# A change to a kernel

A Trainium2 kernel in Tile for eight cores. Each change is traced through the code before it is run; then its result is given, and at the end why.

## The inputs

From the reference program:

~~~python
D_MODEL = 1024
BATCH = 1
SEQ = 2048
DEPTH = 2
DEC_BATCH = 1
DEC_SEQ = 512
PAST_LEN = 128
MIX_WIDTH = D_MODEL
POOL_WIDTH = MIX_WIDTH // 2
ATTN_WIDTH = MIX_WIDTH - POOL_WIDTH
POOL_WINDOWS = (2, 4, 8, 16)
N_POOL_GROUPS = len(POOL_WINDOWS)
POOL_GROUP_DIM = POOL_WIDTH // N_POOL_GROUPS
DIFF_HEAD_DIM = 64
N_HEADS = ATTN_WIDTH // (2 * DIFF_HEAD_DIM)
V_HEAD_DIM = 2 * DIFF_HEAD_DIM
ROPE_THETA = 10000.0
Q_BLOCK = 128
NORM_EPS = 1e-6
SUBLN_EPS = 1e-5
IN_WIDTH = 2 * POOL_WIDTH + 4 * ATTN_WIDTH
SPLIT_POINTS = (POOL_WIDTH, 2 * POOL_WIDTH, 2 * POOL_WIDTH + ATTN_WIDTH,
                2 * POOL_WIDTH + 2 * ATTN_WIDTH, 2 * POOL_WIDTH + 3 * ATTN_WIDTH)
kernel_name = "hybrid_pool_diffattn_encoder"
_drawn_inputs = setup_float32
def setup_float32(seed: int = 0) -> dict:
    key = jax.random.key(0)
    ks = jax.random.split(key, 14)
    f32 = jnp.float32
    return {
        "x_prompt": jax.random.normal(ks[0], (BATCH, SEQ, D_MODEL), f32),
        "x_sample": jax.random.normal(ks[1], (DEC_BATCH, DEC_SEQ, D_MODEL), f32),
        "pre_norm_g": 1.0 + 0.02 * jax.random.normal(ks[2], (DEPTH, D_MODEL), f32),
        "w_in": jax.random.normal(ks[3], (DEPTH, D_MODEL, IN_WIDTH), f32) * D_MODEL ** -0.5,
        "pool_w": jax.random.normal(ks[4], (DEPTH, N_POOL_GROUPS, POOL_GROUP_DIM, POOL_GROUP_DIM), f32) * POOL_GROUP_DIM ** -0.5,
        "pool_scale": 1.0 + 0.02 * jax.random.normal(ks[5], (DEPTH, POOL_WIDTH), f32),
        "lambda_q1": 0.1 * jax.random.normal(ks[6], (DEPTH, DIFF_HEAD_DIM), f32),
        "lambda_k1": 0.1 * jax.random.normal(ks[7], (DEPTH, DIFF_HEAD_DIM), f32),
        "lambda_q2": 0.1 * jax.random.normal(ks[8], (DEPTH, DIFF_HEAD_DIM), f32),
        "lambda_k2": 0.1 * jax.random.normal(ks[9], (DEPTH, DIFF_HEAD_DIM), f32),
        "subln_g": 1.0 + 0.02 * jax.random.normal(ks[10], (DEPTH, V_HEAD_DIM), f32),
        "w_out": jax.random.normal(ks[11], (DEPTH, MIX_WIDTH, D_MODEL), f32) * MIX_WIDTH ** -0.5,
        "post_norm_g": 1.0 + 0.02 * jax.random.normal(ks[12], (DEPTH, D_MODEL), f32),
    }
def setup_float32(seed=0):
    import zlib
    import numpy as np
    out = dict(_drawn_inputs(seed))
    spreads = {}
    factors = {'pool_scale': 3.444, 'lambda_q2': 2.851, 'subln_g': 3.72, 'post_norm_g': 2.752}
    for name, (base, spread) in spreads.items():
        noise = np.random.default_rng([zlib.crc32(name.encode()), seed]).standard_normal(out[name].shape)
        drawn = base * np.exp(spread * noise) if base else spread * noise
        out[name] = __import__('jax').numpy.asarray(drawn.astype(out[name].dtype))
    for name, factor in factors.items():
        out[name] = (out[name] * factor).astype(out[name].dtype)
    return out
def setup_inputs():
    return {k: jnp.asarray(v).astype(jnp.bfloat16) for k, v in setup_float32(0).items()}
~~~

## The kernel

This version passes the check below.

~~~python
import math
from collections import deque
import ml_dtypes
import numpy as np
import concourse.bass as bass
from concourse import mybir
F32 = mybir.dt.float32
BF16 = mybir.dt.bfloat16
I32 = mybir.dt.int32
ACT = mybir.ActivationFunctionType
ALU = mybir.AluOpType
AX = mybir.AxisListType
D = 1024
DEPTH = 2
H = 4
TP = 256
TS = 64
TOK = TP + TS
VW = 516
GROUPS = [list(range(8))]
ROWS = {0: 128, 1: 128, 2: 64}
ZLO, ZHI = 1e-26, 1e26
LN_EPS, SUB_EPS = 1e-6, 1e-5
def input_shard_spec():
    ranks = ("core_a", "core_b", "hbm")
    return {"x_prompt": (None, ranks, None), "x_sample": (None, ranks, None)}
def _tables():
    inv = (10000.0 ** (-np.arange(0, 64, 2, dtype=np.float32) / np.float32(64))).astype(np.float32)
    dims = np.arange(128) % 32
    cs = np.zeros((8, 128, 2, TOK), np.float32)
    cnt = np.zeros((8, 4, TOK), np.float32)
    for r in range(8):
        pos = np.concatenate([r * TP + np.arange(TP), r * TS + np.arange(TS)]).astype(np.float32)
        ang = inv[dims][:, None] * pos[None, :]
        cs[r, :, 0] = np.cos(ang)
        cs[r, :, 1] = np.sin(ang)
        for g in range(4):
            w = 2 << g
            for lo_, n, s, t0 in ((0, TP, 2048, r * TP), (TP, TS, 512, r * TS)):
                t = t0 + np.arange(n)
                lo = np.clip(t - w // 2, 0, s)
                hi = np.clip(t - w // 2 + w, 0, s)
                cnt[r, g, lo_:lo_ + n] = 1.0 / (hi - lo)
    rot = np.zeros((128, 128), np.float32)
    for m in range(128):
        if m % 64 < 32:
            rot[m + 32, m] = -1.0
        else:
            rot[m - 32, m] = 1.0
    blk = np.zeros((128, 2), np.float32)
    blk[:64, 0] = 1.0
    blk[64:, 1] = 1.0
    consts = np.concatenate([rot, np.eye(128, dtype=np.float32), blk], axis=1)
    return cs, cnt, consts
class _Kernel:
    CH = {"A": (128, 320), "B": (0, 128)}
    def __init__(self, tc, ins, outs):
        self.tc, self.nc, self.ins, self.outs = tc, tc.nc, ins, outs
        cs, cnt, cm = _tables()
        self.cs_d = self.nc.inline_tensor(cs)
        self.cnt_d = self.nc.inline_tensor(cnt.astype(ml_dtypes.bfloat16))
        self.cm_d = self.nc.inline_tensor(cm.astype(ml_dtypes.bfloat16))
    def load_consts(self):
        nc, ins, pool = self.nc, self.ins, self.const
        self.x = pool.tile([128, 3, D], BF16, name="x")
        nc.sync.dma_start(out=self.x[:, 1, :], in_=ins["x_prompt"][0, 128:256, :])
        nc.sync.dma_start(out=self.x[0:64, 2, :], in_=ins["x_sample"][0, :, :])
        nc.sync.dma_start(out=self.x[:, 0, :], in_=ins["x_prompt"][0, 0:128, :])
        rows = pool.tile([32, 128], BF16, name="rows")
        cb = pool.tile([128, 258], BF16, name="cb")
        nc.scalar.dma_start(out=cb[:], in_=self.cm_d[:, :])
        self.rot, self.ident = cb[:, 0:128], cb[:, 128:256]
        nc.scalar.dma_start(out=rows[0:16, :], in_=ins["pre_norm_g"].rearrange("l (a b) -> (l a) b", b=128))
        nc.scalar.dma_start(out=rows[16:24, :], in_=ins["pool_scale"].rearrange("l (a b) -> (l a) b", b=128))
        nc.scalar.dma_start(out=rows[24:26, :], in_=ins["subln_g"][:, :])
        self.w = {}
        self.load_w(0, ("k",))
        self.gpid = nc.gpsimd.partition_id()
        self.cs = pool.tile([128, 2, TOK], F32, name="cs")
        nc.gpsimd.dma_start(out=self.cs[:], in_=self.cs_d[bass.ds(self.gpid, 1), :, :, :].rearrange("o p a t -> p (o a) t"))
        self.load_w(0, ("v", "q", "u"))
        pg = self.ps_pj.tile([128, 32], BF16, name="pg", tag="pj")
        self.nhalf = pool.tile([128, 1], F32, name="nhalf")
        nc.vector.memset(self.nhalf[:], -0.5)
        self.qz = pool.tile([128, H, 2, TOK], BF16, name="qz")
        nc.vector.memset(self.qz[:], 0.0)
        self.vl = pool.tile([128, 3, VW], BF16, name="vl")
        nc.vector.memset(self.vl[:], 1.0)
        self.ea = pool.tile([128, 10, 128], BF16, name="ea")
        nc.vector.memset(self.ea[:], 0.0)
        self.rz = pool.tile([128, DEPTH, 3, H, 2], F32, name="rz")
        nc.vector.memset(self.rz[:], 1.0)
        warm = self.ps_av.tile([128, 512], F32, name="warm", tag="av")
        for i in range(10):
            nc.tensor.matmul(warm[:], self.qz[:, 0, 0, 0:128], self.qz[:, 0:4, 0, 0:128], start=True, stop=True)
        nc.tensor.transpose(pg[:, 0:26], rows[0:26, :], self.ident[0:26, 0:26])
        self.gv = pool.tile([128, 32], F32, name="gv")
        nc.vector.tensor_copy(self.gv[:, 0:26], pg[:, 0:26])
    def late_consts(self):
        nc, ins, pool = self.nc, self.ins, self.const
        lam4 = self.work.tile([128, 4, DEPTH * 64], BF16, name="lam4", tag="tt")
        for i, n in enumerate(("lambda_q1", "lambda_k1", "lambda_q2", "lambda_k2")):
            nc.sync.dma_start(out=lam4[:, i, :], in_=ins[n][:, :].rearrange("l d -> (l d)").partition_broadcast(128))
        self.cnt = pool.tile([128, 4, TOK], BF16, name="cnt")
        nc.gpsimd.dma_start(out=self.cnt[:], in_=self.cnt_d[bass.ds(self.gpid, 1), :, :].rearrange("o g t -> (o g t)").partition_broadcast(128))
        self.pw = pool.tile([128, DEPTH, 4, 128], BF16, name="pw")
        nc.sync.dma_start(out=self.pw[:], in_=ins["pool_w"].rearrange("l g c d -> c l g d"))
        self.load_postg(0)
        self.subg = pool.tile([128, DEPTH], F32, name="subg")
        prod = self.work.tile([128, 2, DEPTH, 64], F32, name="lprod", tag="tt")
        nc.vector.tensor_tensor(prod[:, 0], lam4[:, 0, :].rearrange("p (l d) -> p l d", l=DEPTH), lam4[:, 1, :].rearrange("p (l d) -> p l d", l=DEPTH), op=ALU.mult)
        nc.vector.tensor_tensor(prod[:, 1], lam4[:, 2, :].rearrange("p (l d) -> p l d", l=DEPTH), lam4[:, 3, :].rearrange("p (l d) -> p l d", l=DEPTH), op=ALU.mult)
        ls = pool.tile([128, 2, DEPTH], F32, name="ls")
        nc.vector.reduce_sum(ls[:], prod[:], axis=AX.X)
        le = pool.tile([128, 2, DEPTH], F32, name="le")
        nc.scalar.activation(le[:], ls[:], ACT.Exp)
        self.nlam = pool.tile([128, DEPTH], F32, name="nlam")
        nc.vector.tensor_tensor(self.nlam[:], le[:, 1], le[:, 0], op=ALU.subtract)
        for l in range(DEPTH):
            li = 0.8 - 0.6 * math.exp(-0.3 * l)
            nc.vector.tensor_scalar(self.nlam[:, l:l + 1], self.nlam[:, l:l + 1], -li, None, op0=ALU.add)
            nc.vector.tensor_scalar(self.subg[:, l:l + 1], self.gv[:, 24 + l:25 + l], 0.5 * (1.0 - li), None, op0=ALU.mult)
        self.pscale = pool.tile([128, DEPTH * 4], F32, name="pscale")
        nc.vector.tensor_scalar(self.pscale[:], self.gv[:, 16:24], 0.5, None, op0=ALU.mult)
    def load_postg(self, l):
        self.postg = self.const.tile([128, D], BF16, name="postg", tag="postg")
        self.nc.sync.dma_start(out=self.postg[:], in_=self.ins["post_norm_g"][l, :].partition_broadcast(128))
    def load_w(self, l, names, after=None):
        nc, ins = self.nc, self.ins
        cols = {"u": 0, "zp": 512, "q": 1024, "k": 1536, "v": 2048, "za": 2560}
        for n in names:
            t = self.wpool.tile([128, 8, 512], BF16, name="w_" + n, tag="w", bufs=6)
            if n in ("o0", "o1"):
                c = 512 * int(n[1])
                src = ins["w_out"][l, :, c:c + 512]
            else:
                src = ins["w_in"][l, :, cols[n]:cols[n] + 512]
            d = nc.sync.dma_start(out=t[:], in_=src.rearrange("(k p) n -> p k n", p=128))
            if after is not None:
                self.tc.add_manual_dep(d.ins, after.ins.name, mybir.DependencyInfo(mybir.DependencyClass.Sync, mybir.DependencyReason.DATA), reason="exchange first")
            self.w[n] = t
    def fill(self, us):
        if self.hold > 0:
            self.hold -= us + 0.55
            return
        self.debt += us
        while self.debt > 0 and self.fq:
            c = self.step(self.fq, True)
            self.debt = self.debt - c if c >= 0 else 0
    def step(self, q, stream=False):
        try:
            c = next(q[0])
        except StopIteration:
            q.popleft()
            return 0.0
        if c >= 0:
            return c
        if stream:
            self.hold = -c
            return -1.0
        w = -c
        while w > 0 and self.fq2:
            w -= max(0.0, self.step(self.fq2))
        return 0.0
    def drain(self):
        self.hold = self.debt = 0
        while self.fq:
            self.step(self.fq)
    def drain2(self):
        while self.fq2:
            self.step(self.fq2)
        self.flush_pend()
    def run(self, *gens):
        for g in gens:
            self.fq.append(g)
        self.drain()
    def rstd(self, out, mean, eps, part=None):
        eng = self.nc.gpsimd
        if part is None:
            eng.tensor_scalar(out, mean, eps, None, op0=ALU.add)
        else:
            eng.tensor_scalar(out, mean, eps, part, op0=ALU.add, op1=ALU.add)
        eng.tensor_tensor(out, out, self.nhalf[0:out.shape[0], :], op=ALU.pow)
    def square(self, src, m, acc):
        junk = self.work.tile([128, 512], BF16, name="junk", tag="junk")
        self.nc.scalar.activation(junk[0:m], src, ACT.Square, scale=1.0 / 32.0, accum_out=acc)
    def start_norms(self):
        nc, x = self.nc, self.x
        for t in (1, 2, 0):
            m = ROWS[t]
            rs = self.small.tile([128, 1], F32, name="prs", bufs=6)
            ms = self.small.tile([128, 2], F32, name="ms")
            junk = self.work.tile([128, D], BF16, name="junk0", tag="h")
            if t == 2:
                nc.vector.tensor_tensor_reduce(junk[0:m], x[0:m, t, :], x[0:m, t, :], 1.0 / D, 0.0, op0=ALU.mult, op1=ALU.add, accum_out=ms[0:m, 0:1])
            else:
                nc.scalar.activation(junk[0:m], x[0:m, t, :], ACT.Square, scale=1.0 / 32.0, accum_out=ms[0:m, 0:1])
            self.rstd(rs[0:m], ms[0:m, 0:1], LN_EPS)
            self.prs[t] = rs
    def prenorm(self, l, t):
        nc = self.nc
        m = ROWS[t]
        h = self.work.tile([128, D], BF16, name="h", tag="h")
        nc.vector.tensor_scalar(h[0:m], self.x[0:m, t, :], self.prs[t][0:m], None, op0=ALU.mult)
        yield -0.4
        pt = self.ps_pj.tile([128, 8, 128], BF16, name="pt", tag="pj")
        for k in range(8):
            nc.tensor.transpose(pt[:, k, 0:m], h[0:m, k * 128:(k + 1) * 128], self.ident[0:m, 0:m])
        a, b = t * 128, t * 128 + m
        g = self.gv[:, 8 * l:8 * l + 8]
        for k in range(5, 8):
            nc.scalar.mul(self.hT[:, k, a:b], pt[:, k, 0:m], g[:, k:k + 1])
        nc.vector.tensor_tensor(self.hT[:, 0:5, a:b], pt[:, 0:5, 0:m], g[:, 0:5].unsqueeze(2).to_broadcast([128, 5, m]), op=ALU.mult)
        if t == 2:
            nc.vector.tensor_copy(self.hT[:, :, 320:384], self.hT[:, :, 256:320])
        yield -0.8
    def proj(self, n, j, a, b):
        if self.y:
            self.flush_pend()
        ps = self.ps_pj.tile([128, TOK], F32, name="p" + n, tag="pj")[:, 0:b - a]
        for k in range(8):
            self.nc.tensor.matmul(ps, self.w[n][:, k, j * 128:(j + 1) * 128], self.hT[:, k, a:b], start=(k == 0), stop=(k == 7))
            if k == 3:
                self.flush_pend()
            if k % 2 and k < 7:
                yield (b - a) / 975.0
        return ps
    def flush_pend(self):
        if self.pend is not None:
            f, self.pend = self.pend, None
            f()
    def rope1(self, n, j, a, b):
        nc = self.nc
        w = b - a
        ps = yield from self.proj(n, j, a, b)
        kb = self.work.tile([128, TOK], BF16, name="kb", bufs=3)[:, 0:w]
        nc.scalar.copy(kb, ps)
        t1 = self.work.tile([128, TOK], F32, name="t1", tag="f320", bufs=4)[:, 0:w]
        nc.vector.tensor_tensor(t1, ps, self.cs[:, 0, a:b], op=ALU.mult)
        return kb, t1
    def rope2(self, kb, t1, a, b, dsts):
        nc = self.nc
        w = b - a
        pr = self.ps_pj.tile([128, TOK], F32, name="pr", tag="pj")[:, 0:w]
        nc.tensor.matmul(pr, self.rot, kb, start=True, stop=True)
        t2 = self.work.tile([128, TOK], F32, name="t2", tag="f320", bufs=4)[:, 0:w]
        nc.vector.tensor_tensor(t2, pr, self.cs[:, 1, a:b], op=ALU.mult)
        r = None
        for p, lo, hi, d in dsts:
            r = nc.vector.tensor_tensor(d, t1[p, lo - a:hi - a], t2[p, lo - a:hi - a], op=ALU.add)
        return r
    def roped(self, n, a, b, dsts, after=None):
        for h in range(H):
            kb, t1 = yield from self.rope1(n, h, a, b)
            def rest(h=h, kb=kb, t1=t1):
                self.rope2(kb, t1, a, b, dsts(h))
                if h == H - 1 and after is not None:
                    after()
            self.pend = rest
            yield (b - a) / 975.0
    def gather(self, every, mine, stream):
        with self.tc.collective(replica_groups=GROUPS, shared_outs=[every], sems=1, stream=stream + self.sfx) as cc:
            (recv,) = cc.sems
            cc.remote_dma_broadcast_einops(every, mine, remote_sem=recv, repeat="R p f -> S p R f")
            cc.wait_inc(recv, 16, acquire=[every])
    def layer_tiles(self):
        self.hT = self.lay.tile([128, 8, 384], BF16, name="hT")
        self.u = self.lay.tile([128, 4, TOK + 32], BF16, name="u")
        self.ed = self.lay.tile([128, 128], BF16, name="ed")
    def span(self, chunks):
        return min(self.CH[c][0] for c in chunks), max(self.CH[c][1] for c in chunks)
    def k_part(self, chunks):
        a, b = self.span(chunks)
        kl = {c: self.lay.tile([128, H, self.CH[c][1] - self.CH[c][0]], BF16, name="kl" + c) for c in chunks}
        self.kl = kl
        yield from self.roped("k", a, b, lambda h: [(slice(0, 128), *self.CH[c], kl[c][:, h, :]) for c in chunks], lambda: self.k_gather(chunks[0]))
    def k_gather(self, c):
        w = self.CH[c][1] - self.CH[c][0]
        self.kt[c] = self.big.tile([128, 8, H, w], BF16, name="kt" + c, bufs=2 if c == "A" else 1)
        self.gather(self.kt[c][:].rearrange("p r h t -> p r (h t)"), self.kl[c][:].rearrange("p h t -> p (h t)"), "k" + c)
    def v_part(self, c):
        nc = self.nc
        for t in ((1, 2) if c == "A" else (0,)):
            ps = self.ps_pj.tile([128, 512], F32, name="pv", tag="pj")
            for k in range(8):
                nc.tensor.matmul(ps[:], self.hT[:, k, t * 128:(t + 1) * 128], self.w["v"][:, k, :], start=(k == 0), stop=(k == 7))
                if k == 1:
                    self.flush_pend()
                if k % 2 and k < 7:
                    yield 0.52
            self.v_last = nc.scalar.copy(self.vl[:, t, :].rearrange("p (h e) -> p h e", h=H)[:, :, 0:128], ps[:].rearrange("p (h e) -> p h e", h=H))
            yield 0.52
        n = 2 if c == "A" else 1
        self.va[c] = self.big.tile([128, 8, n * VW], BF16, name="va" + c, bufs=n)
        self.gather(self.va[c][:], self.vl[:, 1:3, :].rearrange("p t f -> p (t f)") if c == "A" else self.vl[:, 0, :], "v" + c)
    def fix_k(self):
        self.kts = self.lay.tile([128, H, 8, TS], BF16, name="kts")
        self.nc.vector.tensor_copy(self.kts[:].rearrange("p h r t -> p r h t"), self.kt["A"][:, :, :, 128:192])
    def fix_v(self):
        va = self.va["A"]
        self.nc.vector.tensor_copy(va[64:128, 0:8:2, VW:], va[64:128, 1:8:2, VW:])
    def q_part(self, chunks):
        a, b = self.span(chunks)
        yield from self.roped("q", a, b, lambda h: [(slice(64 * c, 64 * c + 64), a, b, self.qz[64 * c:64 * c + 64, h, c, a:b]) for c in range(2)])
    def u_part(self, chunks):
        nc = self.nc
        a, b = self.span(chunks)
        for g in range(4):
            ps = yield from self.proj("u", g, a, b)
            hi = min(b, TP)
            nc.scalar.copy(self.u[:, g, 8 + a:8 + hi], ps[:, 0:hi - a])
            if b > TP:
                nc.scalar.copy(self.u[:, g, 24 + TP:24 + TP + TS], ps[:, TP - a:b - a])
            yield (b - a) / 975.0
    def edges(self):
        ed = self.ed[:].rearrange("p (g s e) -> p g s e", g=4, s=4)
        for i, o in enumerate((8, TP, 24 + TP, 16 + TP + TS)):
            self.nc.vector.tensor_copy(ed[:, :, i, :], self.u[:, :, o:o + 8])
        self.gather(self.ea[:, 1:9, :], self.ed[:], "e")
    def halos(self):
        eng, ea = self.nc.gpsimd, self.ea
        eg = lambda d, i: ea[:, bass.ds(self.gpid + d, 1), :].rearrange("p o (g s e) -> p (o g) s e", g=4, s=4)[:, :, i, :]
        eng.tensor_copy(self.u[:, :, 0:8], eg(0, 1))
        eng.tensor_copy(self.u[:, :, 8 + TP:16 + TP], eg(2, 0))
        eng.tensor_copy(self.u[:, :, 16 + TP:24 + TP], eg(0, 3))
        eng.tensor_copy(self.u[:, :, 24 + TOK:32 + TOK], eg(2, 2))
    def pool(self, l):
        nc, u = self.nc, self.u
        self.halos()
        yield 0.0
        n = TOK + 32
        df = self.work.tile([128, 4, TOK], BF16, name="df", bufs=1)
        cur, off, step = u, 0, 1
        for g in range(4):
            nxt = self.work.tile([128, 4 - g, n], BF16, name="s%d" % g, tag="s%d" % (g % 2), bufs=1)
            n -= step
            nc.vector.tensor_tensor(nxt[:, :, 0:n], cur[:, off:, 0:n], cur[:, off:, step:step + n], op=ALU.add)
            w = 2 << g
            for a, b, k in ((0, TP, 8), (TP, TOK, 24)):
                o = a + k - w // 2
                nc.vector.tensor_tensor(df[:, g, a:b], nxt[:, 0, o:o + b - a], self.cnt[:, g, a:b], op=ALU.mult)
            cur, off, step = nxt, 1, step * 2
            yield 0.0
        for a, b, k in ((0, TP, 8), (TP, TOK, 24)):
            nc.vector.tensor_tensor(df[:, :, a:b], df[:, :, a:b], u[:, :, a + k:b + k], op=ALU.subtract)
        self.df = df
        yield 0.0
    def pool_mix(self, l):
        nc, df = self.nc, self.df
        self.flush_pend()
        for g in range(4):
            ps = self.ps_pj.tile([128, TOK], F32, name="po", tag="pj")
            nc.tensor.matmul(ps[:], self.pw[:, l, g, :], df[:, g, :], start=True, stop=True)
            nc.vector.scalar_tensor_tensor(self.mix[:, g, :], ps[:], self.pscale[:, 4 * l + g:4 * l + g + 1], self.szp[:, g, :], op0=ALU.mult, op1=ALU.mult)
            yield 0.16
    def silu(self, n):
        nc = self.nc
        out = self.lay.tile([128, 4, TOK], BF16, name="s" + n)
        setattr(self, "s" + n, out)
        for j in range(4):
            ps = yield from self.proj(n, j, 0, TOK)
            th = self.work.tile([128, TOK], F32, name="th", tag="f320", bufs=4)
            nc.scalar.activation(th[:], ps, ACT.Tanh, scale=0.5)
            nc.vector.scalar_tensor_tensor(out[:, j, :], th[:], 1.0, ps, op0=ALU.add, op1=ALU.mult)
            yield TOK / 975.0
    def finish_head(self, l, h, t, av):
        nc = self.nc
        m = ROWS[t]
        r = self.rz[0:m, l, t, h, :]
        nc.vector.reciprocal(r, av[0:m, :, 128])
        o1 = self.work.tile([128, 128], F32, name="o1")
        nc.vector.tensor_scalar(o1[0:m], av[0:m, 1, 0:128], r[:, 1:2], self.nlam[0:m, l:l + 1], op0=ALU.mult, op1=ALU.mult)
        o = self.work.tile([128, 128], F32, name="o", bufs=3)
        nc.vector.scalar_tensor_tensor(o[0:m], av[0:m, 0, 0:128], r[:, 0:1], o1[0:m], op0=ALU.mult, op1=ALU.add)
        ms = self.small.tile([128, 1], F32, name="ms2")
        jk = self.work.tile([128, 128], BF16, name="jk")
        nc.vector.tensor_tensor_reduce(jk[0:m], o[0:m], o[0:m], 1.0 / 128.0, 0.0, op0=ALU.mult, op1=ALU.add, accum_out=ms[0:m])
        rs = self.small.tile([128, 1], F32, name="rs2")
        self.rstd(rs[0:m], ms[0:m], SUB_EPS)
        def tail():
            on = self.work.tile([128, 128], BF16, name="on", bufs=12)
            nc.vector.tensor_scalar(on[0:m], o[0:m], rs[0:m], None, op0=ALU.mult)
            self.on[h, t] = on
        self.later.append([2, tail])
    def tick(self, all=False):
        for e in list(self.later):
            e[0] -= 1
            if all or e[0] <= 0:
                e[1]()
                self.later.remove(e)
    def mixin(self, l, t, heads):
        nc = self.nc
        m = ROWS[t]
        self.flush_pend()
        lo, n = heads[0], len(heads)
        while any((h, t) not in self.on for h in heads):
            self.tick()
        pt = self.ps_pj.tile([128, 4, 128], BF16, name="pm", tag="pj")
        for h in heads:
            nc.tensor.transpose(pt[:, h - lo, 0:m], self.on.pop((h, t))[0:m, :], self.ident[0:m, 0:m])
        s = slice(t * 128, t * 128 + m)
        nc.vector.scalar_tensor_tensor(self.mix[:, 4 + lo:4 + lo + n, s], pt[:, 0:n, 0:m], self.subg[:, l:l + 1], self.sza[:, lo:lo + n, s], op0=ALU.mult, op1=ALU.mult)
        yield -0.5
    def units(self, ts):
        for t in ts:
            for h in range(H):
                if t == 2:
                    yield t, h, 0, True
                else:
                    for i in range(8):
                        yield t, h, i, i == 7
    def scores(self, u):
        nc = self.nc
        t, h, i, _ = u
        sc = self.ps_sc.tile([128, 512], F32, name="sc", tag="sc")
        if t == 2:
            for j in range(4):
                nc.tensor.matmul(sc[:, j * 128:(j + 1) * 128], self.kts[:, h, 2 * j:2 * j + 2, :].rearrange("p r t -> p (r t)"), self.qz[:, h, :, TP:TOK], start=True, stop=True)
        else:
            for e in range(2):
                k = self.kt["AB"[i // 4]][:, 2 * (i % 4) + e, h, 0:128]
                nc.tensor.matmul(sc[:, e * 256:(e + 1) * 256], k, self.qz[:, h, :, t * 128:(t + 1) * 128], start=True, stop=True)
        pt = self.work.tile([128, 512], BF16, name="pT", bufs=4)
        nc.scalar.activation(pt[:], sc[:], ACT.Exp, scale=0.125)
        return pt
    def values(self, u, pt):
        nc = self.nc
        t, h, i, last = u
        if t == 2:
            av = self.ps_av.tile([128, 2, 129], F32, name="av", tag="av")
            for j in range(4):
                for c in range(2):
                    nc.tensor.matmul(av[0:64, c, :], pt[:, j * 128 + c * 64:j * 128 + c * 64 + 64], self.va["A"][:, 2 * j, VW + h * 129:VW + h * 129 + 129], start=(j == 0 and c == 0), stop=(j == 3), skip_group_check=True)
            return av
        if i == 0:
            self.av = self.ps_av.tile([128, 2, 129], F32, name="av", tag="av")
        for e in range(2):
            va = self.va["AB"[i // 4]][:, 2 * (i % 4) + e, h * 129:h * 129 + 129]
            for c in range(2):
                nc.tensor.matmul(self.av[:, c, :], pt[:, e * 256 + c * 128:e * 256 + c * 128 + 128], va, start=(i == 0 and e == 0 and c == 0), stop=(i == 7 and e == 1), skip_group_check=True)
        return self.av
    def stream(self, l, ts, pace, hooks):
        us = list(self.units(ts))
        pts = [self.scores(us[0]), self.scores(us[1])]
        for n, u in enumerate(us):
            if n + 2 < len(us):
                pts.append(self.scores(us[n + 2]))
            self.fill(pace[u[0]])
            av = self.values(u, pts[n])
            self.tick()
            if u[3]:
                self.finish_head(l, u[1], u[0], av)
                if (u[0], u[1]) in hooks:
                    hooks[u[0], u[1]]()
    def out_mm(self, t, ks):
        m = ROWS[t]
        if ks[0] == 0:
            self.y[t] = [None, None]
        for n in range(2):
            if ks[0] == 0:
                self.y[t][n] = self.ps_pj.tile([128, 512], F32, name="y", tag="pj")
            for i, k in enumerate(ks):
                self.nc.tensor.matmul(self.y[t][n][0:m], self.mix[:, k, t * 128:t * 128 + m], self.w["o%d" % n][:, k, :], start=(k == 0), stop=(k == 7))
                if i % 2:
                    yield 0.52
            if ks[-1] == 7:
                if n == 0:
                    self.oms[t] = self.small.tile([128, 2], F32, name="oms")
                self.square(self.y[t][n][0:m], m, self.oms[t][0:m, n:n + 1])
    def out_norm(self, l, t):
        nc, x = self.nc, self.x
        m = ROWS[t]
        rs = self.small.tile([128, 1], F32, name="rs")
        self.rstd(rs[0:m], self.oms[t][0:m, 1:2], LN_EPS, self.oms[t][0:m, 0:1])
        yield -1.8
        last = l + 1 == DEPTH
        for n in range(2):
            s = slice(512 * n, 512 * n + 512)
            tt = self.work.tile([128, 512], F32, name="tt")
            nc.vector.scalar_tensor_tensor(tt[0:m], self.y[t][n][0:m], rs[0:m], self.postg[0:m, s], op0=ALU.mult, op1=ALU.mult)
            nc.vector.tensor_tensor(x[0:m, t, s], tt[0:m], x[0:m, t, s], op=ALU.add)
            if last:
                self.final(t, n)
            if n == 0:
                yield -1.2
        del self.y[t]
        yield -1.2
        if not last:
            prs = self.small.tile([128, 1], F32, name="prs", bufs=6)
            pms = self.small.tile([128, 2], F32, name="pms")
            self.prs[t] = prs
            for n in range(2):
                self.square(x[0:m, t, 512 * n:512 * n + 512], m, pms[0:m, n:n + 1])
            self.rstd(prs[0:m], pms[0:m, 1:2], LN_EPS, pms[0:m, 0:1])
            yield -2.0
    def outproj(self, l, t):
        yield from self.mixin(l, t, range(H))
        yield from self.out_mm(t, range(8))
        yield from self.out_norm(l, t)
    def out_early(self, l, t):
        yield from self.mixin(l, t, range(H - 1))
        yield from self.out_mm(t, range(7))
    def out_late(self, l, t):
        yield from self.mixin(l, t, [H - 1])
        yield from self.out_mm(t, [7])
        yield from self.out_norm(l, t)
    def final(self, t, n):
        m = ROWS[t]
        s = slice(512 * n, 512 * n + 512)
        fin = self.wpool.tile([128, 8, 512], BF16, name="fin", tag="w", bufs=6)
        self.gather(fin[0:m], self.x[0:m, t, s], "f%d" % n)
        if t < 2:
            dst = self.outs[0][0, :, s].rearrange("(r t p) d -> p t r d", r=8, t=2)[:, t]
        else:
            dst = self.outs[1][0, :, s].rearrange("(r p) d -> p r d", r=8)
        self.nc.sync.dma_start(out=dst, in_=fin[0:m])
    def body(self):
        tc = self.tc
        self.sfx = ""
        self.fq, self.fq2, self.later, self.hold, self.debt = deque(), deque(), [], 0, 0
        self.kt, self.va, self.on, self.prs, self.y, self.oms = {}, {}, {}, {}, {}, {}
        self.pend = None
        eng = mybir.EngineType
        with tc.sbuf_pool(name="const", bufs=1) as self.const, tc.sbuf_pool(name="wts", bufs=1) as self.wpool, \
                tc.sbuf_pool(name="lay", bufs=1) as self.lay, tc.sbuf_pool(name="big", bufs=1) as self.big, \
                tc.sbuf_pool(name="work", bufs=2) as self.work, tc.sbuf_pool(name="small", bufs=4) as self.small, \
                tc.psum_pool(name="pj", bufs=3) as self.ps_pj, tc.psum_pool(name="sc", bufs=3) as self.ps_sc, \
                tc.psum_pool(name="av", bufs=2) as self.ps_av, tc.manual_schedule(engines={eng.PE, eng.Activation, eng.DVE}):
            self.load_consts()
            self.layer_tiles()
            self.start_norms()
            self.run(self.prenorm(0, 1), self.prenorm(0, 2), self.prenorm(0, 0))
            self.run(self.k_part("AB"), self.v_part("A"))
            self.k_gather("B")
            self.run(self.v_part("B"), self.u_part("AB"))
            self.edges()
            self.load_w(0, ("zp", "za"), after=self.v_last)
            self.run(self.q_part("AB"))
            self.fix_k()
            self.flush_pend()
            self.late_consts()
            for l in range(DEPTH):
                last = l + 1 == DEPTH
                self.mix = self.lay.tile([128, 8, TOK], BF16, name="mix")
                self.load_w(l, ("o0", "o1"))
                self.fix_v()
                self.fq.extend((self.silu("zp"), self.pool(l), self.silu("za"), self.pool_mix(l), self.outproj(l, 2)))
                def after1(l=l, last=last):
                    self.fq.append(self.outproj(l, 1))
                    if not last:
                        self.fq.append(self.next_a(l + 1))
                hooks = {(1, H - 1): after1, (0, H - 2): lambda l=l: self.fq.append(self.out_early(l, 0))}
                self.stream(l, (2, 1, 0), {2: 0.5, 1: 0.5, 0: 0.5}, hooks)
                self.drain()
                if last:
                    self.run(self.out_late(l, 0))
                else:
                    self.fq2.extend((self.q_part("A"), self.u_part("A")))
                    self.run(self.out_late(l, 0))
                    self.load_w(l + 1, ("zp", "za"))
                    self.load_postg(l + 1)
                    self.run(self.prenorm(l + 1, 0))
                    self.flush_pend()
                    self.run(self.k_part("B"), self.v_part("B"))
                    self.drain2()
                    self.run(self.u_part("B"))
                    self.edges()
                    self.run(self.q_part("B"))
                    self.fix_k()
                    self.flush_pend()
    def next_a(self, l):
        self.load_w(l, ("k", "v", "q", "u"))
        self.layer_tiles()
        yield from self.prenorm(l, 2)
        yield from self.prenorm(l, 1)
        yield from self.k_part("A")
        yield from self.v_part("A")
def kernel(tc, ins, outs):
    _Kernel(tc, ins, outs).body()
~~~

## The check

Each version is built for the chip and then run in the instruction-level simulator with its race detector on. The run must end, and the outputs must be finite and agree with the reference within bounds. A version can fail by a data race, a semaphore race, a deadlock, NaN or inf, wrong values, a read of memory that it has not written, or a refusal by the build. The simulator fills memory that was never written with NaN and refuses most reads of bytes that still belong to an earlier tile. Tile gives a tile its slot at its first write; tiles of one tag take their slots in the order in which the code first writes them, while other ready work may be reordered; a deadlock over slots is found when the kernel is built. The race detector takes semaphore waits and drains, with what follows from them, as order. Queue order serves between TensorE's matmuls and transposes, except in the row-tile case below; on another engine it does not order a compute instruction's write after an earlier compute instruction's read, whatever the distance. It also counts as data races, when nothing orders them, two engines on one PSUM bank and 32-partition quadrant, reads included; two matmuls from different row tiles of one tiling mode into one bank and quadrant; and two Pool instructions in which different Q7 cores both read or both write the same 16 partitions, the cores being counted from each operand's start partition. A wait on an engine's compute instruction covers its earlier compute instructions. Most reads of SBUF or PSUM bytes last written under another tensor's name are refused, padding included.

## Change 1, to the kernel above

~~~diff
--- before.py
+++ after.py
@@ -66,22 +66,24 @@
         nc.sync.dma_start(out=self.x[:, 1, :], in_=ins["x_prompt"][0, 128:256, :])
         nc.sync.dma_start(out=self.x[0:64, 2, :], in_=ins["x_sample"][0, :, :])
         nc.sync.dma_start(out=self.x[:, 0, :], in_=ins["x_prompt"][0, 0:128, :])
-        rows = pool.tile([32, 128], BF16, name="rows")
+        rows = pool.tile([16, 128], BF16, name="rows")
+        nc.sync.dma_start(out=rows[:], in_=ins["pre_norm_g"].rearrange("l (a b) -> (l a) b", b=128))
         cb = pool.tile([128, 258], BF16, name="cb")
-        nc.scalar.dma_start(out=cb[:], in_=self.cm_d[:, :])
+        nc.sync.dma_start(out=cb[:], in_=self.cm_d[:, :])
         self.rot, self.ident = cb[:, 0:128], cb[:, 128:256]
-        nc.scalar.dma_start(out=rows[0:16, :], in_=ins["pre_norm_g"].rearrange("l (a b) -> (l a) b", b=128))
-        nc.scalar.dma_start(out=rows[16:24, :], in_=ins["pool_scale"].rearrange("l (a b) -> (l a) b", b=128))
-        nc.scalar.dma_start(out=rows[24:26, :], in_=ins["subln_g"][:, :])
         self.w = {}
         self.load_w(0, ("k",))
-        self.gpid = nc.gpsimd.partition_id()
+        gpid = nc.gpsimd.partition_id()
+        self.vpid = nc.vector.partition_id()
         self.cs = pool.tile([128, 2, TOK], F32, name="cs")
-        nc.gpsimd.dma_start(out=self.cs[:], in_=self.cs_d[bass.ds(self.gpid, 1), :, :, :].rearrange("o p a t -> p (o a) t"))
-        self.load_w(0, ("v", "q", "u"))
-        pg = self.ps_pj.tile([128, 32], BF16, name="pg", tag="pj")
+        nc.gpsimd.dma_start(out=self.cs[:], in_=self.cs_d[bass.ds(gpid, 1), :, :, :].rearrange("o p a t -> p (o a) t"))
+        self.gpid = gpid
+        self.load_w(0, ("v", "q", "u", "zp"))
+        pg = self.ps_pj.tile([128, 16], BF16, name="pg", tag="pj")
         self.nhalf = pool.tile([128, 1], F32, name="nhalf")
         nc.vector.memset(self.nhalf[:], -0.5)
+        first = pool.tile([128, 1], F32, name="first")
+        nc.scalar.activation(first[:], self.nhalf[:], ACT.Exp)
         self.qz = pool.tile([128, H, 2, TOK], BF16, name="qz")
         nc.vector.memset(self.qz[:], 0.0)
         self.vl = pool.tile([128, 3, VW], BF16, name="vl")
@@ -93,11 +95,18 @@
         warm = self.ps_av.tile([128, 512], F32, name="warm", tag="av")
         for i in range(10):
             nc.tensor.matmul(warm[:], self.qz[:, 0, 0, 0:128], self.qz[:, 0:4, 0, 0:128], start=True, stop=True)
-        nc.tensor.transpose(pg[:, 0:26], rows[0:26, :], self.ident[0:26, 0:26])
-        self.gv = pool.tile([128, 32], F32, name="gv")
-        nc.vector.tensor_copy(self.gv[:, 0:26], pg[:, 0:26])
+        nc.tensor.transpose(pg[:], rows[:], self.ident[0:16, 0:16])
+        self.gv = pool.tile([128, 16], F32, name="gv")
+        nc.vector.tensor_copy(self.gv[:], pg[:])
     def late_consts(self):
         nc, ins, pool = self.nc, self.ins, self.const
+        rows = pool.tile([10, 128], BF16, name="rows2")
+        nc.sync.dma_start(out=rows[0:8, :], in_=ins["pool_scale"].rearrange("l (a b) -> (l a) b", b=128))
+        nc.sync.dma_start(out=rows[8:10, :], in_=ins["subln_g"][:, :])
+        pg = self.ps_pj.tile([128, 10], BF16, name="pg2", tag="pj")
+        nc.tensor.transpose(pg[:], rows[:], self.ident[0:10, 0:10])
+        gs = pool.tile([128, 10], F32, name="gs")
+        nc.vector.tensor_copy(gs[:], pg[:])
         lam4 = self.work.tile([128, 4, DEPTH * 64], BF16, name="lam4", tag="tt")
         for i, n in enumerate(("lambda_q1", "lambda_k1", "lambda_q2", "lambda_k2")):
             nc.sync.dma_start(out=lam4[:, i, :], in_=ins[n][:, :].rearrange("l d -> (l d)").partition_broadcast(128))
@@ -119,9 +128,9 @@
         for l in range(DEPTH):
             li = 0.8 - 0.6 * math.exp(-0.3 * l)
             nc.vector.tensor_scalar(self.nlam[:, l:l + 1], self.nlam[:, l:l + 1], -li, None, op0=ALU.add)
-            nc.vector.tensor_scalar(self.subg[:, l:l + 1], self.gv[:, 24 + l:25 + l], 0.5 * (1.0 - li), None, op0=ALU.mult)
+            nc.vector.tensor_scalar(self.subg[:, l:l + 1], gs[:, 8 + l:9 + l], 0.5 * (1.0 - li), None, op0=ALU.mult)
         self.pscale = pool.tile([128, DEPTH * 4], F32, name="pscale")
-        nc.vector.tensor_scalar(self.pscale[:], self.gv[:, 16:24], 0.5, None, op0=ALU.mult)
+        nc.vector.tensor_scalar(self.pscale[:], gs[:, 0:8], 0.5, None, op0=ALU.mult)
     def load_postg(self, l):
         self.postg = self.const.tile([128, D], BF16, name="postg", tag="postg")
         self.nc.sync.dma_start(out=self.postg[:], in_=self.ins["post_norm_g"][l, :].partition_broadcast(128))
@@ -140,32 +149,42 @@
                 self.tc.add_manual_dep(d.ins, after.ins.name, mybir.DependencyInfo(mybir.DependencyClass.Sync, mybir.DependencyReason.DATA), reason="exchange first")
             self.w[n] = t
     def fill(self, us):
-        if self.hold > 0:
-            self.hold -= us + 0.55
-            return
         self.debt += us
-        while self.debt > 0 and self.fq:
-            c = self.step(self.fq, True)
-            self.debt = self.debt - c if c >= 0 else 0
-    def step(self, q, stream=False):
+        spent = 0.55
+        while self.debt > 0:
+            c = None
+            if self.fq and self.hold <= 0:
+                c = self.step(self.fq)
+                if c is not None and c < 0:
+                    self.hold = -c
+                    c = None
+            if c is None:
+                if not self.fq2:
+                    self.debt = 0
+                    break
+                c = self.step(self.fq2)
+                if c is None or c < 0:
+                    self.debt = 0
+                    break
+                self.hold -= c
+            self.debt -= c
+        self.hold -= spent
+    def step(self, q):
         try:
-            c = next(q[0])
+            return next(q[0])
         except StopIteration:
             q.popleft()
             return 0.0
-        if c >= 0:
-            return c
-        if stream:
-            self.hold = -c
-            return -1.0
-        w = -c
-        while w > 0 and self.fq2:
-            w -= max(0.0, self.step(self.fq2))
-        return 0.0
     def drain(self):
+        w = max(self.hold, 0)
         self.hold = self.debt = 0
         while self.fq:
-            self.step(self.fq)
+            while w > 0 and self.fq2:
+                w -= max(0.0, self.step(self.fq2) or 0.0)
+            self.tick()
+            c = self.step(self.fq)
+            assert c is not None or self.fq2 or self.later
+            w = 0.55 if c is None else max(0.0, -c)
     def drain2(self):
         while self.fq2:
             self.step(self.fq2)
@@ -233,7 +252,7 @@
         nc = self.nc
         w = b - a
         ps = yield from self.proj(n, j, a, b)
-        kb = self.work.tile([128, TOK], BF16, name="kb", bufs=3)[:, 0:w]
+        kb = self.work.tile([128, TOK], BF16, name="kb", bufs=2)[:, 0:w]
         nc.scalar.copy(kb, ps)
         t1 = self.work.tile([128, TOK], F32, name="t1", tag="f320", bufs=4)[:, 0:w]
         nc.vector.tensor_tensor(t1, ps, self.cs[:, 0, a:b], op=ALU.mult)
@@ -315,11 +334,11 @@
     def edges(self):
         ed = self.ed[:].rearrange("p (g s e) -> p g s e", g=4, s=4)
         for i, o in enumerate((8, TP, 24 + TP, 16 + TP + TS)):
-            self.nc.vector.tensor_copy(ed[:, :, i, :], self.u[:, :, o:o + 8])
+            self.e_last = self.nc.vector.tensor_copy(ed[:, :, i, :], self.u[:, :, o:o + 8])
         self.gather(self.ea[:, 1:9, :], self.ed[:], "e")
     def halos(self):
-        eng, ea = self.nc.gpsimd, self.ea
-        eg = lambda d, i: ea[:, bass.ds(self.gpid + d, 1), :].rearrange("p o (g s e) -> p (o g) s e", g=4, s=4)[:, :, i, :]
+        eng, ea = self.nc.vector, self.ea
+        eg = lambda d, i: ea[:, bass.ds(self.vpid + d, 1), :].rearrange("p o (g s e) -> p (o g) s e", g=4, s=4)[:, :, i, :]
         eng.tensor_copy(self.u[:, :, 0:8], eg(0, 1))
         eng.tensor_copy(self.u[:, :, 8 + TP:16 + TP], eg(2, 0))
         eng.tensor_copy(self.u[:, :, 16 + TP:24 + TP], eg(0, 3))
@@ -347,6 +366,8 @@
         yield 0.0
     def pool_mix(self, l):
         nc, df = self.nc, self.df
+        while "zp" not in self.ready:
+            yield None
         self.flush_pend()
         for g in range(4):
             ps = self.ps_pj.tile([128, TOK], F32, name="po", tag="pj")
@@ -363,6 +384,7 @@
             nc.scalar.activation(th[:], ps, ACT.Tanh, scale=0.5)
             nc.vector.scalar_tensor_tensor(out[:, j, :], th[:], 1.0, ps, op0=ALU.add, op1=ALU.mult)
             yield TOK / 975.0
+        self.ready.add(n)
     def finish_head(self, l, h, t, av):
         nc = self.nc
         m = ROWS[t]
@@ -391,10 +413,10 @@
     def mixin(self, l, t, heads):
         nc = self.nc
         m = ROWS[t]
+        while "za" not in self.ready or any((h, t) not in self.on for h in heads):
+            yield None
         self.flush_pend()
         lo, n = heads[0], len(heads)
-        while any((h, t) not in self.on for h in heads):
-            self.tick()
         pt = self.ps_pj.tile([128, 4, 128], BF16, name="pm", tag="pj")
         for h in heads:
             nc.tensor.transpose(pt[:, h - lo, 0:m], self.on.pop((h, t))[0:m, :], self.ident[0:m, 0:m])
@@ -439,19 +461,17 @@
             for c in range(2):
                 nc.tensor.matmul(self.av[:, c, :], pt[:, e * 256 + c * 128:e * 256 + c * 128 + 128], va, start=(i == 0 and e == 0 and c == 0), stop=(i == 7 and e == 1), skip_group_check=True)
         return self.av
-    def stream(self, l, ts, pace, hooks):
+    def stream(self, l, ts, pace):
         us = list(self.units(ts))
         pts = [self.scores(us[0]), self.scores(us[1])]
         for n, u in enumerate(us):
             if n + 2 < len(us):
                 pts.append(self.scores(us[n + 2]))
-            self.fill(pace[u[0]])
+            self.fill(pace)
             av = self.values(u, pts[n])
             self.tick()
             if u[3]:
                 self.finish_head(l, u[1], u[0], av)
-                if (u[0], u[1]) in hooks:
-                    hooks[u[0], u[1]]()
     def out_mm(self, t, ks):
         m = ROWS[t]
         if ks[0] == 0:
@@ -484,7 +504,7 @@
             if n == 0:
                 yield -1.2
         del self.y[t]
-        yield -1.2
+        yield -1.2 if t == 0 else -2.5
         if not last:
             prs = self.small.tile([128, 1], F32, name="prs", bufs=6)
             pms = self.small.tile([128, 2], F32, name="pms")
@@ -519,7 +539,7 @@
         self.sfx = ""
         self.fq, self.fq2, self.later, self.hold, self.debt = deque(), deque(), [], 0, 0
         self.kt, self.va, self.on, self.prs, self.y, self.oms = {}, {}, {}, {}, {}, {}
-        self.pend = None
+        self.pend, self.ready = None, set()
         eng = mybir.EngineType
         with tc.sbuf_pool(name="const", bufs=1) as self.const, tc.sbuf_pool(name="wts", bufs=1) as self.wpool, \
                 tc.sbuf_pool(name="lay", bufs=1) as self.lay, tc.sbuf_pool(name="big", bufs=1) as self.big, \
@@ -534,7 +554,7 @@
             self.k_gather("B")
             self.run(self.v_part("B"), self.u_part("AB"))
             self.edges()
-            self.load_w(0, ("zp", "za"), after=self.v_last)
+            self.load_w(0, ("za",), after=self.e_last)
             self.run(self.q_part("AB"))
             self.fix_k()
             self.flush_pend()
@@ -544,19 +564,16 @@
                 self.mix = self.lay.tile([128, 8, TOK], BF16, name="mix")
                 self.load_w(l, ("o0", "o1"))
                 self.fix_v()
-                self.fq.extend((self.silu("zp"), self.pool(l), self.silu("za"), self.pool_mix(l), self.outproj(l, 2)))
-                def after1(l=l, last=last):
-                    self.fq.append(self.outproj(l, 1))
-                    if not last:
-                        self.fq.append(self.next_a(l + 1))
-                hooks = {(1, H - 1): after1, (0, H - 2): lambda l=l: self.fq.append(self.out_early(l, 0))}
-                self.stream(l, (2, 1, 0), {2: 0.5, 1: 0.5, 0: 0.5}, hooks)
+                self.ready.clear()
+                self.fq2.extend((self.silu("zp"), self.silu("za")))
+                self.fq.extend((self.late(10), self.pool(l), self.pool_mix(l), self.outproj(l, 2), self.outproj(l, 1)))
+                if not last:
+                    self.fq.append(self.next_a(l + 1))
+                self.fq.append(self.out_early(l, 0))
+                self.stream(l, (2, 1, 0), 0.5)
                 self.drain()
-                if last:
-                    self.run(self.out_late(l, 0))
-                else:
-                    self.fq2.extend((self.q_part("A"), self.u_part("A")))
-                    self.run(self.out_late(l, 0))
+                self.run(self.out_late(l, 0))
+                if not last:
                     self.load_w(l + 1, ("zp", "za"))
                     self.load_postg(l + 1)
                     self.run(self.prenorm(l + 1, 0))
@@ -568,6 +585,8 @@
                     self.run(self.q_part("B"))
                     self.fix_k()
                     self.flush_pend()
+    def late(self, us):
+        yield -us
     def next_a(self, l):
         self.load_w(l, ("k", "v", "q", "u"))
         self.layer_tiles()
@@ -575,5 +594,6 @@
         yield from self.prenorm(l, 1)
         yield from self.k_part("A")
         yield from self.v_part("A")
+        self.fq2.extend((self.u_part("A"), self.q_part("A")))
 def kernel(tc, ins, outs):
     _Kernel(tc, ins, outs).body()
~~~

### Trace

1. The hunks in diff order.
 - `load_consts`: `rows` shrinks to [16,128], its loads and the `cb` load move to the sync queue, and `vpid` is new. `zp` is loaded early (tag "w", 6 slots). `pg` is [128,16], `gv` is [128,16], and a one-column Exp goes into `first`.
 - `late_consts`: new `rows2` [10,128], `pg2` (tag "pj") and `gs` [128,10] feed `subg` and `pscale`.
 - `fill`/`step`/`drain`: during a hold, `fq2` work runs; None means blocked.
 - `kb` goes from 3 to 2 buffers.
 - `edges` records `e_last`; `halos` moves from Pool to DVE with `vpid`.
 - `pool_mix` and `mixin` yield None until `ready` and `on` allow them; `silu` adds to `ready`; `stream` drops its hooks.
 - `out_norm`: the hold before the next statistics becomes 2.5 for t≠0.
 - `body`: the silus go to `fq2`; `fq` is late, pool, pool_mix, outproj 2, outproj 1, next_a, out_early.
 - `next_a` now ends with `self.fq2.extend((self.u_part("A"), self.q_part("A")))`.

2. Constants. `pg` is written in full by the transpose of 16 rows, and `gv[:, 8*l:8*l+8]` reads at most column 15. `gs` columns 0..7 are pool scales and 8..9 the subln rows, matching `gs[:, 8 + l:9 + l]`. Both DMAs together fill the 10 rows of `rows2` before its transpose. `first` reads `nhalf` after its memset. All written before read.

3. Tag "w". The order is k, v, q, u, zp, za, o0, o1. o0 and o1 need the slots of k and v, whose matmuls are traced before the loop. In layer 0 `next_a` then takes q, u, zp and za; both silus must be traced first, and `mixin` blocks on "za" before outproj 2, which stands ahead of `next_a`. The next zp/za take the o0/o1 slots after `out_late`. In layer 1, `fin` takes released slots. No cycle is visible here.

4. `kb` with 2 buffers: `proj` flushes the pending rope at k == 3, before `rope1` takes the next `kb`. At most one old `kb` is live then, so two suffice.

5. `halos` on DVE: SBUF source and destination, a register offset from the vector engine's own `vpid`, range 0..9 of `ea`'s 10 rows. The edge rows 0 and 9 are memset to 0. `ea` and `u` are tracked tiles, so the gather and copies are ordered by Tile.

6. Can `next_a` replace `self.kt["A"]` while t = 0 scores still read it? The stream makes 4 + 32 + 32 = 68 fills of 0.5. `silu` costs 16 × 0.328 = 5.25 each. `late(10)` lasts about 10 fills, during which zp nearly finishes; za follows while `mixin(2)` yields None, and with pool_mix 0.64 about 22 fills are gone. Then outproj 2: one fill for −0.5, about 8 for eight yields of 0.52, then holds 1.8, 1.2, 2.5, 2.0. With `fq2` empty each fill takes only 0.55 off a hold, so these take 4 + 3 + 5 + 4 = 16. That reaches about fill 48. Outproj 1 needs another 25, about 73 > 68. So `next_a` runs in `drain`, after the last score was issued. `kt` and `va` are safe.

7. The `assert` in `drain`: `tick` runs before each step, so heads left in `later` mature while earlier `fq` work runs. "za" is ready. In layer 1 a None is met with `later` non-empty. It holds.

8. Next is the end of layer 0's `drain`, with tag "pj" holding `bufs=3` slots. `next_a` finishes by extending `fq2`; `step` returns 0.0, so w = 0. `out_early(0, 0)` is stepped: `mixin` takes `pm`, transposes three heads, and the DVE writes `mix`. It yields −0.5, so w = 0.5.

9. The inner loop `while w > 0 and self.fq2` now steps `u_part("A")`. `proj("u", 0, 128, 320)` takes a "pj" tile and yields 192/975 = 0.197 at k = 1, 3 and 5. w goes 0.5, 0.303, 0.106, −0.09, and the loop stops. Matmuls k = 0..5 are traced; 6 and 7 and the ScalarE copies that end the tile are not. `self.pend` is None, since `v_part` flushed at k == 1, so nothing else is taken.

10. `out_mm(0, range(7))` runs next. It takes `y[0][0]` and `y[0][1]` from "pj". Its yields are +0.52, giving w = 0, so `fq2` is not stepped. `pm` is released by the DVE read of step 8, so the three slots are now: the unfinished u tile, y0, y1. `out_early` ends, `fq` is empty and `drain` returns.

11. `self.run(self.out_late(l, 0))`: the new `drain` sets `w = max(self.hold, 0)`, and `hold` was zeroed, so w = 0 and `fq2` is not stepped first. `mixin(l, 0, [3])` finds (3, 0) in `on` and allocates another `pm` with tag "pj", a fourth live tile. Could any slot be free by then? The u tile needs matmuls k = 6, 7 and a copy, traced after this transpose. y0 and y1 need the k = 7 matmuls of `out_mm(0, [7])` and the reads of `out_norm`, also traced after.

12. Could TensorE reorder them? `tc.manual_schedule(engines={eng.PE, ...})` fixes PE to the written order, and tiles of one tag are first written in code order. So the transpose into `pm` waits for a slot that only later PE instructions can release. That is a cycle. `proj`'s guard `if self.y: self.flush_pend()` does not help: it concerns a pending rope, and `self.y` was empty when this `proj` began. The removed code put these `fq2` generators in only just before `run(out_late)`, whose first step took `pm` before any `proj` opened; that protection left with the move.

13. Does the count depend on step 6's estimate? Only on `next_a` preceding `out_early`, which `fq`'s order fixes, and on out_early running in `drain`, for which the margin is all of `next_a`'s work. Layer 1 has an empty `fq2` there: y0, y1, pm make 3.

14. Forecast: the first and certain fault is the circular wait over the three "pj" PSUM slots at layer 0's `out_late`, which the build should find as a deadlock. No data race, unwritten read or wrong value was found ahead of it.

Verdict before the run: it deadlocks (chance of passing: 4 in 100).

### Result

The version deadlocked.

~~~text
concourse.bass_interp.DeadlockException: Deadlock detected!
Tile postg_1889 (needed by I-1890, InstDMACopy from kernel.py::136) is waiting for a slot of tag 'postg' (without tag= or offset=, a tile's tag is its name) of pool 'const' (bufs=1); all of that tag's slots are held by postg_525.
Tile w_zp_1885 (needed by I-1886, InstDMACopy from kernel.py::147) is waiting for a slot of tag 'w' of pool 'wts' (bufs=6); all of that tag's slots are held by w_k_1578, w_o0_544, w_o1_546, w_q_1582, w_u_1584, w_v_1580.
Tile pm_1751 (needed by I-1752, InstMatmult from kernel.py::422) is waiting for a slot of tag 'pj' of pool 'pj' (bufs=3); all of that tag's slots are held by pu_1728, y_1735, y_1743.
If the tiles on a line above must be live at the same time, raise bufs= for their tag or give some of them another tag.
Core 0, ins I-1753, InstTensorScalarPtr from kernel.py::424 deadlocked waiting for instruction I-1752, InstMatmult from kernel.py::422 to complete in instruction I-1753
Core 0, ins I-1754, InstMatmult from kernel.py::241 deadlocked waiting for instruction I-1752, InstMatmult from kernel.py::422 to start in instruction I-1754
Core 0, ins I-1755, InstMatmult from kernel.py::241 deadlocked waiting for instruction I-1754, InstMatmult from kernel.py::241 to start in instruction I-1755
Core 0, ins I-1756, InstTensorCopy from kernel.py::330 deadlocked waiting for instruction I-1755, InstMatmult from kernel.py::241 to complete in instruction I-1756
Core 0, ins I-1757, InstTensorCopy from kernel.py::332 deadlocked waiting for instruction I-1755, InstMatmult from kernel.py::241 to complete in instruction I-1757
Core 0, ins I-1757, InstTensorCopy from kernel.py::332 deadlocked waiting for instruction I-1756, InstTensorCopy from kernel.py::330 to start in instruction I-1757
Core 0, ins I-1759, InstMatmult from kernel.py::241 deadlocked waiting for instruction I-1752, InstMatmult from kernel.py::422 to start in instruction I-1759
[cut]
~~~

## Trying a fix

Steps 8 to 12 found this fault. I-1752 is the out_late transpose into pm_1751; pu_1728 is the half-done u tile, and y_1735 and y_1743 are y0 and y1. The w_zp_1885 and postg_1889 lines follow from it. The early fq2.extend in next_a is at fault.

~~~diff
--- before.py
+++ after.py
@@ -573,4 +573,6 @@
                 self.stream(l, (2, 1, 0), 0.5)
                 self.drain()
+                if not last:
+                    self.fq2.extend((self.u_part("A"), self.q_part("A")))
                 self.run(self.out_late(l, 0))
                 if not last:
@@ -595,5 +597,4 @@
         yield from self.k_part("A")
         yield from self.v_part("A")
-        self.fq2.extend((self.u_part("A"), self.q_part("A")))
 def kernel(tc, ins, outs):
     _Kernel(tc, ins, outs).body()
~~~

With fq2 filled after the drain, w is 0 at out_late, so pm is taken beside y0 and y1 and read before any u tile opens. Later q ropes flush first while y lives, hence three slots suffice. This needs head (3, 0) ready, which the ticks in `drain` give. The main risk is a race or another slot cycle in code the deadlock hid, such as halos on the vector engine or layer 1; none was found. Chance of passing: 82 in 100.

The patched version passed the check.

The run confirms that moving the `fq2.extend` line removes the slot cycle, and that the code behind it passes the check; the patched version was not run on a chip. The patch cures the fault. It gives up the u work in the −0.5 hold of `out_early`; the rest of the change stays. Another place to mend is `drain`, which could finish an opened `proj` before it steps `fq` again.

## Why change 1 failed

The slots of one tag are handed out in the written order, and under `tc.manual_schedule` PE also runs in that order. So a tile that PE writes first may not wait for a slot whose release needs a later PE instruction. The rule comes from the code and the message.

Before the change, `fq2` was filled only just before `out_late`, whose first step took `pm` and issued its read before any `proj` opened.

On a chip. The build stops while the instructions are being ordered, so no program exists and nothing reaches a chip.

The trace in hindsight. Steps 8 to 12 decided it, and they hold. One statement is false. Step 7: "In layer 1 a None is met with `later` non-empty". Head 2 of t = 0 ends at unit 59, counted from 0, and matures in the stream at unit 61. By step 6's pace head 3 gets its two ticks in `drain` before `out_late` asks for it, so no None is met there and the assert holds anyway. Step 6's fill count is an estimate that no message confirms. The failing version was not run past the deadlock; the patched version passed, with layer 1 and `halos` on the vector engine as the change wrote them.

To carry over. When work that is interleaved by a time budget is queued earlier, count the PSUM tiles of its tag that are still open where the interleaving stops, add those that the following steps hold at once before it resumes (here two y tiles and `pm`), and compare the sum with `bufs` under the fixed PE order.
